# A change to a kernel

A Trainium2 kernel in raw Bass for eight cores. Each change is traced through the code before it is run; then its result is given, and at the end why.

## The inputs

From the reference program:

~~~python
D_MODEL = 1024
BATCH = 16
SEQ = 256
DEPTH = 4
DEC_BATCH = 4
DEC_SEQ = 1024
PAST_LEN = 256
GRID_W = 64
N_MIXERS = 2
N_DIFF_LAYERS = (DEPTH + 1) // 2
N_NA_LAYERS = DEPTH // 2
DIFF_DK = 64
DIFF_DV = 2 * DIFF_DK
DIFF_HEADS = D_MODEL // (2 * DIFF_DK)
NA_DH = 64
NA_HEADS = D_MODEL // NA_DH
NA_KH_MAX = 8
NA_KW = 16
NA_QB_W = 16
NA_KB_W = NA_QB_W + NA_KW
D_FF = 4 * D_MODEL
ROPE_BASE = 10000.0
EPS = 1e-6
NEG_INF = -1e30
def setup_inputs(seed: int = 0) -> dict:
    key = jax.random.key(seed)
    ks = jax.random.split(key, 40)
    def nrm(k, shape, scale=1.0):
        return jax.random.normal(k, shape, jnp.float32) * scale
    D = D_MODEL
    return {
        "x_prompt": nrm(ks[0], (BATCH, SEQ, D)),
        "x_sample": nrm(ks[1], (DEC_BATCH, DEC_SEQ, D)),
        "cache_diff_k": nrm(ks[2], (DEC_BATCH, N_DIFF_LAYERS, PAST_LEN, DIFF_HEADS, 2 * DIFF_DK)),
        "cache_diff_v": nrm(ks[3], (DEC_BATCH, N_DIFF_LAYERS, PAST_LEN, DIFF_HEADS, DIFF_DV)),
        "cache_na_k": nrm(ks[4], (DEC_BATCH, N_NA_LAYERS, PAST_LEN, NA_HEADS, NA_DH)),
        "cache_na_v": nrm(ks[5], (DEC_BATCH, N_NA_LAYERS, PAST_LEN, NA_HEADS, NA_DH)),
        "c": nrm(ks[6], (DEC_BATCH, D)),
        "c_ctx": nrm(ks[7], (D,)),
        "w_ada": nrm(ks[8], (DEPTH, D, 6 * D), 0.5 * D ** -0.5),
        "b_ada": nrm(ks[9], (DEPTH, 6 * D), 0.01),
        "norm_mix_g": 1.0 + nrm(ks[10], (DEPTH, D), 0.02),
        "norm_mlp_g": 1.0 + nrm(ks[11], (DEPTH, D), 0.02),
        "w_fc1": nrm(ks[12], (DEPTH, D, D_FF), D ** -0.5),
        "w_fc2": nrm(ks[13], (DEPTH, D_FF, D), D_FF ** -0.5),
        "w_qkv_diff": nrm(ks[14], (N_DIFF_LAYERS, D, 3 * D), D ** -0.5),
        "w_o_diff": nrm(ks[15], (N_DIFF_LAYERS, DIFF_HEADS * DIFF_DV, D), (DIFF_HEADS * DIFF_DV) ** -0.5),
        "q_norm_diff_g": 1.0 + nrm(ks[16], (N_DIFF_LAYERS, DIFF_DK), 0.02),
        "k_norm_diff_g": 1.0 + nrm(ks[17], (N_DIFF_LAYERS, DIFF_DK), 0.02),
        "lambda_q1": nrm(ks[18], (N_DIFF_LAYERS, DIFF_DK), 0.1),
        "lambda_k1": nrm(ks[19], (N_DIFF_LAYERS, DIFF_DK), 0.1),
        "lambda_q2": nrm(ks[20], (N_DIFF_LAYERS, DIFF_DK), 0.1),
        "lambda_k2": nrm(ks[21], (N_DIFF_LAYERS, DIFF_DK), 0.1),
        "subln_g": 1.0 + nrm(ks[22], (N_DIFF_LAYERS, DIFF_DV), 0.02),
        "w_qkv_na": nrm(ks[23], (N_NA_LAYERS, D, 3 * D), D ** -0.5),
        "w_o_na": nrm(ks[24], (N_NA_LAYERS, NA_HEADS * NA_DH, D), (NA_HEADS * NA_DH) ** -0.5),
        "q_norm_na_g": 1.0 + nrm(ks[25], (N_NA_LAYERS, NA_DH), 0.02),
        "k_norm_na_g": 1.0 + nrm(ks[26], (N_NA_LAYERS, NA_DH), 0.02),
        "rel_bias_na": nrm(ks[27], (N_NA_LAYERS, NA_HEADS, 2 * NA_KH_MAX - 1, 2 * NA_KW - 1), 0.1),
    }
~~~

## The kernel

This version passes the check below. Parts that the changes do not touch are left out, as marked.

~~~python
import math
from contextlib import ExitStack
import numpy as np
import concourse.bass as bass
import concourse.mybir as mybir
from concourse.bass_utils import run_bass_kernel_spmd
F32 = mybir.dt.float32
BF16 = mybir.dt.bfloat16
AF = mybir.ActivationFunctionType
ALU = mybir.AluOpType
AX = mybir.AxisListType
D = 1024
NT = 1024
DEPTH = 4
L_CTX = 256
EPS = 1e-6
MASKED = -30000.0
N_CORES = 8
NS = 4
def is_na(l):
    return l % 2 == 1
def spread(groups, extra):
    out = []
    for i, g in enumerate(groups):
        out += g + extra.get(i, [])
    return out
def late_norm(l, w, start):
    got = {start: [("nsq", l, w, 7, 1), ("nrs", l, w, 1)]}
    for i in range(4):
        got[start + 1 + i] = [("nap", l, w, 2 * i, 1), ("nap", l, w, 2 * i + 1, 1)]
    return got
def proj_order(l):
    groups, back = [], []
    for j in range(4):
        for hf in range(2):
            for i in range(2):
                for X in range(2):
                    g = (l, X, 2 * j + i, hf)
                    items = [("qk",) + g]
                    back.append(g)
                    if len(back) >= 2:
                        items.append(("qn",) + back[-2])
                        if is_na(l):
                            items.append(("qf",) + back[-2])
                        elif len(back) >= 3:
                            items.append(("qf",) + back[-3])
                    groups.append(items)
                groups.append([("v", l, j // 2, hf * 4 + (j % 2) * 2 + i)])
    tail = [("qn",) + back[-1]]
    tail += [("qf",) + back[-1]] if is_na(l) else [("qf",) + back[-2], ("qf",) + back[-1]]
    extra = late_norm(l, 0, 0) if l > 0 else {0: [("nrs", l, 0, 1)], **{
        1 + i: [("nap", l, 0, 2 * i, 1), ("nap", l, 0, 2 * i + 1, 1)] for i in range(4)}}
    if l == 0:
        for i in range(4):
            extra[12 + 8 * i] = extra.get(12 + 8 * i, []) + [("ada", 0, 4 + i)]
    if is_na(l):
        tail.append(("vex", l))
    return [("ones", l)] + spread(groups, extra) + tail
def diff_order(l):
    ada = [("ada", 0, s) for s in range(8, 12)] + [("ada", 1, s) for s in range(12)] if l == 0 else \
        [("ada", l + 1, s) for s in range(12)]
    tiles = [(u, kb) for u in range(16) for kb in range(10)]
    out = [("ds", l) + tiles[0], ("ds", l) + tiles[1]]
    for n, (u, kb) in enumerate(tiles):
        out.append(("dv", l, u, kb))
        if n + 2 < len(tiles):
            out.append(("ds", l) + tiles[n + 2])
        if kb == 1 and u < len(ada):
            out.append(ada[u])
        if u > 0 and kb in (1, 3, 6):
            out.append(("de", l, u - 1, {1: 1, 3: 2, 6: 3}[kb]))
        if kb == 9:
            out.append(("de", l, u, 0))
    return out, [[("de", l, 15, 1)], [("de", l, 15, 2)], [("de", l, 15, 3)]]
# ... lines 75 to 82 left out
    for n, it in enumerate(stream):
# ... lines 84 to 93 left out
    groups = [[("o", l, m, hf)] for hf in range(2) for m in range(8)]
    extra = {}
    for i, items in enumerate(late):
        extra[i] = list(items)
    for n in range(16):
        m, hf = n % 8, n // 8
        if (m, hf) != (7, 1):
            extra[n + 2 if n < 14 else 15] = extra.get(n + 2 if n < 14 else 15, []) + [("nsq", l, 1, m, hf)]
    extra[9] = extra[9] + [("nrs", l, 1, 0)]
# ... lines 103 to 105 left out
def mlp_order(l):
    pairs = [(s, hf) for s in (0, 1) for hf in (0,)] + [(s, 1) for s in (0, 1)]
    pairs += [(s, hf) for s in range(2, 8) for hf in range(2)]
    groups = [[("f1", l, 4 * s + m4, hf)] for s, hf in pairs for m4 in range(4)]
    extra = late_norm(l, 1, 0)
    if l + 1 < DEPTH and not is_na(l + 1):
        ada = [("ada", l + 1, s) for s in range(6, 12)]
    elif l + 2 < DEPTH and not is_na(l + 2):
        ada = [("ada", l + 2, s) for s in range(6)]
    else:
        ada = []
    for i, it in enumerate(ada):
        extra[20 + 8 * i] = [it]
    out = spread(groups, extra)
    if l + 1 < DEPTH:
        out.append(("modd", l + 1, 0))
    if l + 1 < DEPTH and is_na(l + 1):
        out += [("bt", l + 1, u) for u in range(2)]
    elif l + 1 < DEPTH:
        out.append(("tab", l + 1))
    parts = [(m, hf, q) for m in range(8) for hf in range(2) for q in range(4)]
    for m, hf, q in parts:
        out.append(("f2", l, m, hf, q))
        if l + 1 < DEPTH and q == 1 and (m, hf) != (0, 0):
            pm, phf = (m, 0) if hf == 1 else (m - 1, 1)
            out.append(("nsq", l + 1, 0, pm, phf))
            if (pm, phf) == (7, 0):
                out.append(("nrs", l + 1, 0, 0))
                out += [("nap", l + 1, 0, c, 0) for c in range(8)]
        if l + 1 == DEPTH and q == 3:
            out.append(("y", m, hf))
    return out
def whole_order():
    out = [("ada", 0, s) for s in range(4)]
    out += [("nsq", 0, 0, c, hf) for hf in range(2) for c in range(8)]
    out += [("modd", 0, 0), ("nrs", 0, 0, 0)] + [("nap", 0, 0, c, 0) for c in range(8)] + [("tab", 0)]
    for l in range(DEPTH):
        out += proj_order(l)
        att, late = na_order(l) if is_na(l) else diff_order(l)
        out += att + o_order(l, late) + mlp_order(l)
    return with_loads(out)
def slab_key(it):
    kind = it[0]
# ... lines 149 to 163 left out
    for n, it in enumerate(order):
# ... lines 165 to 171 left out
    for n, it in enumerate(order):
# ... lines 173 to 178 left out
NA_PARTS = {
# ... lines 180 to 185 left out
def build_program():
    nc = bass.Bass("TRN2", target_bir_lowering=False)
    order = whole_order()
    seen, nth, at = {}, {}, {}
    for n, it in enumerate(order):
        nth[it] = seen.get(it[0], 0)
# ... lines 192 to 194 left out
    for it in order:
# ... lines 196 to 198 left out
    for n, it in enumerate(order):
# ... lines 200 to 211 left out
    ring_a = {it: n for n, it in enumerate(
        i for i in order if i[0] in ("qk", "v") or (i[0] == "ada" and i[1] == 0 and 4 <= i[2] < 8))}
    ring_a_items = sorted(ring_a, key=lambda k: ring_a[k])
    a_layer = [sum(1 for i in ring_a_items if i[0] in ("qk", "v") and i[1] < l or i[0] == "ada" and l > 0)
               for l in range(DEPTH + 1)]
    stream_na = {}
    for l in (1, 3):
        for it in order:
# ... lines 220 to 222 left out
    def count(kind, it):
        return sum(1 for k in order[:at[it]] if k[0] == kind)
    kth = {}
    for it in order:
        if it[0] == "qf" and it[2] == 1:
            kth[it[1:]] = len(kth)
    def diff_nth(it):
        return nth[it] - 32 * (it[1] // 2)
    ada_before = {it: count("ada", it) for it in order if it[0] in ("modd", "qk", "qn", "v", "de")}
    ot_before = {it: sum(1 for k in order[:at[it]] if k[0] == "de" and k[3] == 3) for it in order if it[0] == "ada"}
    CONST_SP, CONST_POOL = 16 * 8, 16 * 5
    def din(name, shape):
        return nc.dram_tensor(name, list(shape), F32, kind="ExternalInput").ap()
    def dout(name, shape):
        return nc.dram_tensor(name, list(shape), F32, kind="ExternalOutput").ap()
# ... lines 238 to 265 left out
    with es:
        def sb(name, shape, dt):
            return es.enter_context(nc.sbuf_tensor(name, list(shape), dt))
        def sem(name):
            return es.enter_context(nc.semaphore(name))
        xT = sb("xT_sb", (128, 8, NT), F32)
        hT = sb("hT", (128, 8 * NT), BF16)
# ... lines 273 to 279 left out
        V1n = work[:, 0:8448].rearrange("p (t h e) -> p t h e", t=8, h=16)
        Vsn = work[:, 8448:16896].rearrange("p (t h e) -> p t h e", t=8, h=16)
        kX = work[:, 16896:18944].rearrange("p (h c n) -> p h c n", h=2, c=8)
        kT = work[:, 18944:27136].rearrange("p (c t) -> p c t", c=8)
        PT = [work[:, 27136 + i * 1024:27136 + (i + 1) * 1024] for i in range(6)]
# ... lines 285 to 329 left out
        ps = es.enter_context(nc.psum_tensor("ps", [128, 4096], F32))
# ... lines 331 to 333 left out
        ada_mm, ada_ok, modv_ok = sem("ada_mm"), sem("ada_ok"), sem("modv_ok")
# ... lines 335 to 339 left out
        q_t1, q_t2, q_t3, q_fin, k_bf, k_st = (sem("q_t1"), sem("q_t2"), sem("q_t3"), sem("q_fin"), sem("k_bf"),
                                               [sem("k_st0"), sem("k_st1")])
        v_mm, v_act, v_bf, v_st = sem("v_mm"), sem("v_act"), sem("v_bf"), [sem("v_st0"), sem("v_st1")]
        vex_ld, vex_ok, bt_ld = sem("vex_ld"), sem("vex_ok"), [sem("bt_ld%d" % i) for i in range(4)]
        sd_mm, ex_d, av_d, ed_c, ed_u, ed_s, ed_t, ed_q, ed_ss, ed_ln, ed_rs, ed_on, ed_tr, ot_d = [
            sem(k) for k in ("sd_mm", "ex_d", "av_d", "ed_c", "ed_u", "ed_s", "ed_t", "ed_q", "ed_ss", "ed_ln", "ed_rs",
                             "ed_on", "ed_tr", "ot_d")]
# ... lines 347 to 349 left out
        f1_mm, f1_relu, f1_sq, f2_mm, f2_dve = [sem(k) for k in ("f1_mm", "f1_relu", "f1_sq", "f2_mm", "f2_dve")]
        y_st = sem("y_st")
        def half(hf):
            return slice(hf * 512, (hf + 1) * 512)
        def bank(b):
            return ps[:, b * 512:(b + 1) * 512]
        def acc_d(a):
            return ps[:, (4 + a // 3) * 512 + (a % 3) * 130:(4 + a // 3) * 512 + (a % 3) * 130 + 129]
        def accs_d(b):
            na = (3, 3, 2)[b]
            return ps[:, (4 + b) * 512:(4 + b) * 512 + na * 130].rearrange("p (a n) -> p a n", n=130)[:, :, 0:129]
        def nsq_slot(it):
            return nsb[nth[it] % 4]
        def slab(it):
            return slabs[slab_buf[slab_key(it)]]
        def ring_bank(it):
            n = ring_a[it] - a_layer[it[1]]
            return (0, 1, 2, 3, 6, 7)[n % 6] if is_na(it[1]) else n % 4
        def ada_bank(it):
            return ring_bank(it) if it in ring_a else 7
        block = es.enter_context(nc.Block())
        @block.sync
        def sync_program(e):
            e.dma_start(out=condT[:], in_=cond_d).then_inc(const_sp, 16)
            e.dma_start(out=xT[:, :, half(0)], in_=x_d[:, :, half(0)]).then_inc(x_ld[0], 16)
            e.dma_start(out=badaT[:], in_=b_ada_d).then_inc(const_sp, 16)
            e.dma_start(out=gnorm[:], in_=gnorm_d).then_inc(const_sp, 16)
            e.dma_start(out=qkg[:], in_=qkg_d).then_inc(const_sp, 16)
            e.dma_start(out=subg[:], in_=subg_d).then_inc(const_sp, 16)
            e.dma_start(out=lamv[:], in_=lamv_d).then_inc(const_sp, 16)
            e.dma_start(out=onesf[:], in_=ones_d[0:64, :]).then_inc(const_sp, 16)
            e.dma_start(out=flag[:], in_=flag1_d).then_inc(const_sp, 16)
            e.dma_start(out=xT[:, :, half(1)], in_=x_d[:, :, half(1)]).then_inc(x_ld[1], 16)
            for it in order:
                kind, n = it[0], nth[it]
                if kind == "tab":
                    if n >= 1:
                        e.wait_ge(add_n, 48)
                    e.dma_start(out=tab[0], in_=cos_d).then_inc(tab_ld, 16)
                    e.dma_start(out=tab[1], in_=sin_d).then_inc(tab_ld, 16)
                elif kind == "bt":
                    l, u = it[1:]
                    if u < 2:
                        e.wait_ge(q_t1, 32 * (l // 2 + 1))
                        e.wait_ge(q_t2, 32 * (l // 2 + 1))
                    elif u < 4:
                        e.wait_ge(q_mm, 32 * (l + 1))
                        e.wait_ge(v_mm, 16 * (l + 1))
                    else:
                        e.wait_ge(add_n, 3 * (16 * (l // 2) + u - 3))
                    e.dma_start(out=bt[u % 4], in_=bias_d[l // 2, u].rearrange("p (h n) -> p h n", h=2)) \
                        .then_inc(bt_ld[u % 4], 16)
                elif kind == "v":
                    l, s, t = it[1:]
                    e.wait_ge(v_act, n + 1)
                    e.dma_start(out=nv_d[l][t * 128:(t + 1) * 128, half(s)], in_=vst[n % 2][:]) \
                        .then_inc(v_st[n % 2], 16)
                elif kind == "qf" and it[2] == 1:
                    l, X, c, hf = it[1:]
                    kk = kth[it[1:]]
                    e.wait_ge(q_fin, n + 1)
                    e.dma_start(out=nk_d[l, c][:, half(hf)], in_=kst[kk % 2]).then_inc(k_st[kk % 2], 16)
                elif kind == "vex":
                    l = it[1]
                    e.wait_ge(v_bf, 16 * (l + 1))
                    e.wait_ge(ones_ok, l + 1)
                    for h in range(2):
                        for g in range(4):
                            for r in range(4):
                                src = r * 16 if h == 0 else 64 + r * 16 + 8
                                dst = g * 32 + r * 8
                                e.dma_start(out=Vsn[dst:dst + 8, 2 + h], in_=V1n[src:src + 8, 4 * (1 - h) + g]) \
                                    .then_inc(vex_ld, 16)
                elif kind == "y":
                    m, hf = it[1:]
                    e.wait_ge(f2_dve, 16 * (DEPTH - 1) + 2 * m + hf + 1)
                    e.dma_start(out=y_d[:, m, half(hf)], in_=xT[:, m, half(hf)]).then_inc(y_st, 16)
            e.wait_ge(v_st[0], 16 * 8 * DEPTH)
            e.wait_ge(v_st[1], 16 * 8 * DEPTH)
            e.wait_ge(k_st[0], 16 * 8 * DEPTH)
            e.wait_ge(k_st[1], 16 * 8 * DEPTH)
            e.wait_ge(y_st, 16 * 16)
        @block.gpsimd
        def pool_program(e):
            def slab_free(key):
# ... lines 435 to 437 left out
                if it[0] == "ada":
                    e.wait_ge(ada_mm, nth[it] + 1)
                elif it[0] == "qk":
                    e.wait_ge(q_mm, nth[it] + 1)
                elif it[0] == "v":
                    e.wait_ge(v_mm, nth[it] + 1)
                elif it[0] == "o":
                    e.wait_ge(o_mm, nth[it] + 1)
                elif it[0] == "f1":
                    e.wait_ge(f1_mm, nth[it] + 1)
                else:
                    e.wait_ge(f2_mm, 16 * it[1] + 2 * it[2] + 2)
            src_of = {"ada": w_ada_d, "qk": w_qk_d, "v": w_v_d, "o": w_o_d, "f1": w_fc1_d, "f2": w_fc2_d}
            for it in order:
# ... lines 452 to 501 left out
                elif kind == "qf" and it[2] == 1:
                    l, X, c, hf = it[1:]
                    src = kst[kth[it[1:]] % 2]
                    ins = e.tensor_copy(out=kT[:, c, half(hf)], in_=src)._wait_ge(q_fin, n + 1)
                    if is_na(l):
                        src = src.rearrange("p (g b r e) -> p g b r e", g=4, b=2, r=4)
                        src = src[:, :, 0, :, 0:8] if hf == 1 else src[:, :, 1, :, 8:16]
                        ins = e.tensor_copy(out=kX[:, 1 - hf, c].rearrange("p (g r e) -> p g r e", g=4, r=4), in_=src)
                    ins.then_inc(k_bf, 1)
                elif kind == "de" and it[3] == 1:
                    U = 16 * (it[1] // 2) + it[2]
# ... lines 513 to 517 left out
        def pe_program(e):
            def ring_free(it):
                a = ring_a[it]
                l = it[1]
                n = a - a_layer[l]
                if n < 4:
                    if l >= 1:
                        e.wait_ge(f2_dve, 16 * (l - 1) + 12 + n + 1)
                    return
                if is_na(l) and n < 6:
                    e.wait_ge(ada_ok, ada_before[it])
                    return
                old = ring_a_items[a - (6 if is_na(l) else 4)]
                if old[0] == "v":
                    e.wait_ge(v_act, nth[old] + 1)
                elif old[0] == "ada":
                    e.wait_ge(ada_ok, nth[old] + 1)
                elif is_na(l):
                    e.wait_ge(q_fin, nth[("qf",) + old[1:]] + 1)
                else:
                    e.wait_ge(q_t1, diff_nth(old) + 1)
            e.wait_ge(const_sp, CONST_SP)
            e.wait_ge(const_pool, CONST_POOL)
            e.wait_ge(lam_p, 4)
            e.matmul(ps[:, 7 * 512:7 * 512 + 4], onesf[:, :], lamp[:, :], start=True, stop=True).then_inc(lam_mm, 1)
            for it in order:
                kind, n = it[0], nth[it]
# ... lines 545 to 547 left out
                if kind == "ada":
                    b = ada_bank(it)
# ... lines 550 to 552 left out
                    if it in ring_a:
                        ring_free(it)
                    else:
                        if n >= 1:
                            e.wait_ge(ada_ok, n)
                        if ot_before[it]:
                            e.wait_ge(ot_d, ot_before[it])
# ... lines 560 to 574 left out
                elif kind == "qk":
# ... lines 576 to 578 left out
                    for kc in range(8):
                        if X == 0 and c == 0:
                            e.wait_ge(n_h, nth["nap", l, 0, kc, hf] + 1)
                        ins = e.matmul(bank(ring_bank(it)), slab(it)[:, kc * 512 + col:kc * 512 + col + 128],
                                       h3[:, kc, half(hf)], start=kc == 0, stop=kc == 7)
# ... lines 584 to 624 left out
                elif kind == "dv":
                    l, u, kb = it[1:]
                    c, hq = u // 2, u % 2
                    U = 16 * (l // 2) + u
# ... lines 629 to 634 left out
                    for a in range(8):
# ... lines 636 to 639 left out
                        V = V1d if own else Vsd
                        ins = e.matmul(acc_d(a), PT[n % 6][:, m * 512 + qb * 128:m * 512 + (qb + 1) * 128],
# ... lines 642 to 644 left out
                elif kind == "de" and it[3] == 3:
                    l, u = it[1:3]
                    U = 16 * (l // 2) + u
                    if U >= 1:
                        e.wait_ge(ot_d, U)
                    e.wait_ge(ada_ok, ada_before[it])
                    e.wait_ge(ed_on, U + 1)
                    for qb in range(4):
# ... lines 653 to 655 left out
                elif kind == "ns":
                    l, u, k = it[1:]
                    c, h = u // 2, u % 2
                    R = stream_na[it]
# ... lines 660 to 692 left out
                elif kind == "nv":
                    l, u, k = it[1:]
                    c, h = u // 2, u % 2
                    U = 16 * (l // 2) + u
# ... lines 697 to 702 left out
                    for p in range(2):
# ... lines 704 to 706 left out
                        for qb, col, w, blk, every in parts:
                            if blk == "c":
                                V = Vsn[:, k, 2 * c + p, 0:65]
                            elif blk == "ex":
                                V = Vsn[:, 2 + h, 2 * c + p, 0:65]
                            elif every:
                                V = V1n[:, 4 * h + int(blk[1]), 2 * c + p, 0:65]
                            else:
                                V = Vsn[:, 3 + 2 * h + int(blk[1]), 2 * c + p, 0:65]
                            orow = slice(0, 128) if w == 128 else (slice(64, 128) if h == 0 else slice(0, 64))
                            o0 = (6 + p) * 512 + qb * 66
                            ins = e.matmul(ps[orow, o0:o0 + 65], PT[n % 6][:, p * 512 + col:p * 512 + col + w], V,
# ... lines 719 to 721 left out
                elif kind == "nt":
                    l, u = it[1:]
                    U = 16 * (l // 2) + u
                    R = stream_na[it]
                    if R >= 3:
                        e.wait_ge(ex_n, nth[na_slot[l, R - 3]] + 1)
                    e.wait_ge(en_on, U + 1)
                    for qb in range(4):
# ... lines 730 to 749 left out
                elif kind == "f1":
# ... lines 751 to 755 left out
                    for kc in range(8):
                        if f == 0:
                            e.wait_ge(n_h, nth["nap", l, 1, kc, hf] + 1)
                        ins = e.matmul(bank(n % 4), slab(it)[:, kc * 512 + (f % 4) * 128:kc * 512 + (f % 4) * 128 + 128],
                                       h3[:, kc, half(hf)], start=kc == 0, stop=kc == 7)
                    ins.then_inc(f1_mm, 1)
                elif kind == "f2":
                    l, m, hf, q = it[1:]
                    g = 16 * l + 2 * m + hf
                    if q == 0:
                        if g % 16 < 4:
                            e.wait_ge(f1_relu, 64 * l + 60 + g % 4 + 1)
                        else:
                            e.wait_ge(f2_dve, g - 3)
                    for kc in range(8 * q, 8 * q + 8):
                        if m == 0:
                            e.wait_ge(f1_sq, nth["f1", l, kc, hf] + 1)
                        ins = e.matmul(bank(g % 4), slab(it)[:, kc * 128:(kc + 1) * 128], h1T[:, kc, half(hf)],
                                       start=kc == 0, stop=kc == 31)
                    if q == 3:
                        ins.then_inc(f2_mm, 1)
        @block.scalar
        def act_program(e):
            e.wait_ge(const_sp, CONST_SP)
            e.activation(out=scb[:], in_=condT[:], func=AF.Silu).then_inc(scb_ok, 1)
            e.activation(out=lame[:], in_=ps[:, 7 * 512:7 * 512 + 4], func=AF.Exp)._wait_ge(lam_mm, 1).then_inc(lam_e, 1)
            for it in order:
                kind, n = it[0], nth[it]
                if kind == "nsq":
                    l, w, c, hf = it[1:]
                    if w == 1:
                        e.wait_ge(o_dve, nth["o", l, c, hf] + 1)
                        if c == 0 and hf == 0 and not is_na(l):
                            e.wait_ge(ed_ss, 16 * (l // 2 + 1))
                    elif l == 0:
                        e.wait_ge(x_ld[hf], 16)
                    else:
                        e.wait_ge(f2_dve, 16 * (l - 1) + 2 * c + hf + 1)
                    if n >= 4:
                        e.wait_ge(n_mm, n - 3)
                    e.activation(out=nsq_slot(it), in_=xT[:, c, half(hf)], func=AF.Square).then_inc(n_sq, 1)
                elif kind == "nrs":
                    l, w, hf = it[1:]
                    e.activation(out=rsn[hf], in_=bank(4 + hf), func=AF.Ln, bias=EPS, scale=1.0 / D) \
                        ._wait_ge(n_mm, nth["nsq", l, w, 7, hf] + 1).then_inc(n_ln, 1)
                    e.activation(out=rsn[hf], in_=rsn[hf], func=AF.Exp, scale=-0.5) \
                        ._wait_ge(n_ln, n + 1).then_inc(n_rs, 1)
                elif kind == "nap":
                    l, w, c, hf = it[1:]
                    if c == 0 and hf == 0:
                        e.wait_ge(modv_ok, nth["modd", l, w] + 1)
                    e.activation(out=h3[:, c, half(hf)], in_=tw[n % 2][:], func=AF.Identity,
                                 bias=modT[:, l, w * 24 + c:w * 24 + c + 1],
# ... lines 809 to 833 left out
                elif kind == "ds":
                    l, u, kb = it[1:]
                    if n % 160 == 0:
                        e.wait_ge(q_fin, 32 * (l + 1))
                        e.wait_ge(k_bf, 16 * (l + 1))
                        e.wait_ge(k_st[0], 16 * 8 * (l + 1))
                        e.wait_ge(k_st[1], 16 * 8 * (l + 1))
                    if n >= 6:
                        e.wait_ge(av_d, n - 5)
                    e.activation(out=PT[n % 6], in_=ps[:, 1024 * (n % 2):1024 * (n % 2) + 1024], func=AF.Exp,
                                 scale=0.125)._wait_ge(sd_mm, n + 1).then_inc(ex_d, 1)
                elif kind == "de" and it[3] == 2:
                    U = 16 * (it[1] // 2) + it[2]
# ... lines 847 to 850 left out
                elif kind == "ns":
                    l, u, k = it[1:]
                    R = stream_na[it]
                    if R == 0:
                        e.wait_ge(k_st[0], 16 * 8 * (l + 1))
                        e.wait_ge(k_st[1], 16 * 8 * (l + 1))
                        e.wait_ge(k_bf, 16 * (l + 1))
                    if n >= 6:
# ... lines 859 to 861 left out
                    e.activation(out=PT[n % 6], in_=ps[:, 1024 * (R % 3):1024 * (R % 3) + 1024], func=AF.Exp) \
# ... lines 863 to 869 left out
        def dve_program(e):
            e.wait_ge(const_sp, CONST_SP)
            for i in range(2):
                for j in range(2):
                    e.tensor_tensor(out=lamp[:, 2 * i + j:2 * i + j + 1], in0=lamv[:, 4 * i + 2 * j:4 * i + 2 * j + 1],
                                    in1=lamv[:, 4 * i + 2 * j + 1:4 * i + 2 * j + 2], op=ALU.mult).then_inc(lam_p, 1)
            e.tensor_scalar(qg8[:], qkg[:, 8:10], 0.125, None, op0=ALU.mult).then_inc(small_ok, 1)
            for i in range(2):
                lam_init = 0.8 - 0.6 * math.exp(-0.3 * 2 * i)
# ... lines 879 to 884 left out
            for it in order:
                kind, n = it[0], nth[it]
                if kind == "ada":
                    l, s = it[1:]
                    b = ada_bank(it)
                    e.tensor_tensor(out=modT[:, l, 4 * s:4 * s + 4], in0=ps[:, b * 512:b * 512 + 4],
                                    in1=badaT[:, 48 * l + 4 * s:48 * l + 4 * s + 4], op=ALU.add) \
                        ._wait_ge(ada_mm, n + 1).then_inc(ada_ok, 1)
                elif kind == "modd":
                    l, w = it[1:]
                    e.wait_ge(ada_ok, ada_before[it])
                    e.scalar_tensor_tensor(out=modv[:, l, 8 * w:8 * w + 8], in0=modT[:, l, 24 * w + 8:24 * w + 16],
                                           scalar=1.0, in1=gnorm[:, 16 * l + 8 * w:16 * l + 8 * w + 8],
# ... lines 898 to 931 left out
                elif kind == "qf":
                    l, X, c, hf = it[1:]
                    if X == 1:
                        kk = kth[it[1:]]
                        if kk >= 2:
                            e.wait_ge(k_bf, kk - 1)
                            e.wait_ge(k_st[kk % 2], 16 * (kk // 2))
                        dst = kst[kk % 2]
                    else:
# ... lines 941 to 943 left out
                        e.scalar_tensor_tensor(out=dst, in0=bank(ring_bank(("qk", l, X, c, hf))), scalar=g,
                                               in1=rs[n % 2][:], op0=ALU.mult, op1=ALU.mult) \
# ... lines 946 to 951 left out
                elif kind == "vex":
                    l = it[1]
                    e.tensor_scalar(Vsn[:, 2:4], Vsn[:, 2:4], flag[:, 0:1], None, op0=ALU.mult) \
                        ._wait_ge(vex_ld, 16 * 32 * (l // 2 + 1)).then_inc(vex_ok, 1)
                elif kind == "de":
# ... lines 957 to 959 left out
                    U = 16 * i + u
# ... lines 961 to 998 left out
                elif kind == "ns" and it[3] >= 2:
                    l, u, k = it[1:]
                    R = stream_na[it]
# ... lines 1002 to 1006 left out
                elif kind == "ne":
                    l, u = it[1:]
                    U = 16 * (l // 2) + u
# ... lines 1010 to 1016 left out
                    O = ps[:, 3072:4096].rearrange("p (h n) -> p h n", h=2)[:, :, 0:264]
                    O = O.rearrange("p h (b n) -> p h b n", n=66)
# ... lines 1019 to 1023 left out
                elif kind == "nt":
                    l, u = it[1:]
                    U = 16 * (l // 2) + u
# ... lines 1027 to 1037 left out
                elif kind == "f2" and it[4] == 3:
                    l, m, hf, q = it[1:]
                    g = 16 * l + 2 * m + hf
                    e.scalar_tensor_tensor(out=xT[:, m, half(hf)], in0=bank(g % 4), scalar=modT[:, l, 40 + m:41 + m],
                                           in1=xT[:, m, half(hf)], op0=ALU.mult, op1=ALU.add) \
                        ._wait_ge(f2_mm, g + 1).then_inc(f2_dve, 1)
    return nc
def _const_tables():
# ... lines 1046 to 1060 left out
def _token_order():
    half, g, b, r, e = np.meshgrid(np.arange(2), np.arange(4), np.arange(2), np.arange(4), np.arange(16),
                                   indexing="ij")
    return ((4 * g + r) * 64 + 32 * half + 16 * b + e).reshape(-1)
def _rope_tables(tokens):
    n_freq = 16
    freqs = (np.float32(10000.0) ** (-np.arange(n_freq, dtype=np.float32) / np.float32(n_freq))).astype(np.float32)
    ang_row = (tokens // 64).astype(np.float32)[None, :] * freqs[:, None]
    ang_col = (tokens % 64).astype(np.float32)[None, :] * freqs[:, None]
    ang = np.zeros((128, NT), np.float32)
    for p in range(128):
        d = p % 64
        ang[p] = ang_row[d % 16] if d < 32 else ang_col[d % 16]
    return np.cos(ang).astype(np.float32), np.sin(ang).astype(np.float32)
def _bias_tables(rel):
# ... lines 1076 to 1078 left out
    dq = 4 * (q // 128 - 1) + (q % 64) // 16
    for half in range(2):
        kcol = (32 * half + 16 * (p // 64) + p % 16)[:, None]
        krow = ((p % 64) // 16)[:, None]
        qcol = (32 * half + 16 * ((q % 128) // 64) + q % 16)[None, :]
# ... lines 1084 to 1087 left out
        parts = [(128, dr >= -4), (512, dr <= 3)]
# ... lines 1089 to 1092 left out
        qrow2 = (4 * (n // 64) + (n % 64) // 16)[None, :]
        qcol2 = ((16 if half == 0 else 32) + n % 16)[None, :]
# ... lines 1095 to 1109 left out
_NC_CACHE = {}
def kernel(x_prompt, x_sample, cache_diff_k, cache_diff_v, cache_na_k, cache_na_v, c, c_ctx,
# ... lines 1112 to 1118 left out
    def col_t(v, ncol):
        return np.asarray(v, np.float32).reshape(ncol, 128).T
    def slabs_of(w, n):
        w = np.asarray(w, np.float32)
        k, m = w.shape[0] // 128, w.shape[1] // n
        return w.reshape(k, 128, n, m).transpose(2, 1, 0, 3).reshape(n, 128, k * m)
# ... lines 1125 to 1154 left out
    def chunks_t(x):
        return f(x.T.reshape(8, 128, NT).transpose(1, 0, 2))
# ... lines 1157 to 1179 left out
    R = res.results
    def tokens_of(y):
        return y.transpose(2, 1, 0).reshape(NT, D)
# ... lines 1183 to 1186 left out
    def gather(per_core, H):
        out = np.concatenate([a.reshape(2, 4, 256, D).transpose(1, 0, 2, 3) for a in per_core], axis=0)
        return np.ascontiguousarray(out.reshape(16, 2, 256, H, D // H)).astype(np.float32)
    nk = [R[4 + g]["nk"].transpose(0, 3, 1, 2).reshape(DEPTH, NT, D) for g in range(4)]
    nv = [R[4 + g]["nv"] for g in range(4)]
# ... lines 1192 to 1194 left out
~~~

## The check

Each version is built for the chip and then run in the instruction-level simulator with its race detector on. The run must end, and the outputs must be finite and agree with the reference within bounds. A version can fail by a data race, a semaphore race, a deadlock, NaN or inf, wrong values, a read of memory that it has not written, or a refusal by the build. The simulator fills memory that was never written with NaN and refuses most reads of bytes that still belong to an earlier tile.

## Change 1, to the kernel above

~~~diff
--- before.py
+++ after.py
@@ -31,40 +31,44 @@
     return got
 def proj_order(l):
     groups, back = [], []
+    vs = [("v", l, s, t) for s in range(2) for t in range(8)]
+    nv = [3, 3, 3, 3, 2, 2, 0, 0]
     for j in range(4):
-        for hf in range(2):
-            for i in range(2):
-                for X in range(2):
-                    g = (l, X, 2 * j + i, hf)
-                    items = [("qk",) + g]
-                    back.append(g)
-                    if len(back) >= 2:
-                        items.append(("qn",) + back[-2])
-                        if is_na(l):
-                            items.append(("qf",) + back[-2])
-                        elif len(back) >= 3:
-                            items.append(("qf",) + back[-3])
-                    groups.append(items)
-                groups.append([("v", l, j // 2, hf * 4 + (j % 2) * 2 + i)])
+        blocks = [[(X, i, hf) for X in (1, 0) for i in range(2)] for hf in range(2)]
+        if j == 3:
+            blocks = [[(X, i, hf) for hf in range(2) for i in range(2)] for X in (1, 0)]
+        for b, block in enumerate(blocks):
+            here = [vs.pop(0) for _ in range(nv[2 * j + b])]
+            for n, (X, i, hf) in enumerate(block):
+                g = (l, X, 2 * j + i, hf)
+                items = [("qk",) + g]
+                back.append(g)
+                if len(back) >= 2:
+                    items.append(("qn",) + back[-2])
+                    if is_na(l):
+                        items.append(("qf",) + back[-2])
+                    elif len(back) >= 3:
+                        items.append(("qf",) + back[-3])
+                groups.append(items)
+                if n >= 1 and here:
+                    groups.append([here.pop(0)])
     tail = [("qn",) + back[-1]]
     tail += [("qf",) + back[-1]] if is_na(l) else [("qf",) + back[-2], ("qf",) + back[-1]]
     extra = late_norm(l, 0, 0) if l > 0 else {0: [("nrs", l, 0, 1)], **{
         1 + i: [("nap", l, 0, 2 * i, 1), ("nap", l, 0, 2 * i + 1, 1)] for i in range(4)}}
-    if l == 0:
-        for i in range(4):
-            extra[12 + 8 * i] = extra.get(12 + 8 * i, []) + [("ada", 0, 4 + i)]
     if is_na(l):
-        tail.append(("vex", l))
+        extra[43] = [("vex", l)]
+        tail.append(("vxm", l))
     return [("ones", l)] + spread(groups, extra) + tail
 def diff_order(l):
-    ada = [("ada", 0, s) for s in range(8, 12)] + [("ada", 1, s) for s in range(12)] if l == 0 else \
+    ada = [("ada", 0, s) for s in range(4, 12)] + [("ada", 1, s) for s in range(4)] if l == 0 else \
         [("ada", l + 1, s) for s in range(12)]
     tiles = [(u, kb) for u in range(16) for kb in range(10)]
     out = [("ds", l) + tiles[0], ("ds", l) + tiles[1]]
     for n, (u, kb) in enumerate(tiles):
-        out.append(("dv", l, u, kb))
         if n + 2 < len(tiles):
             out.append(("ds", l) + tiles[n + 2])
+        out.append(("dv", l, u, kb))
         if kb == 1 and u < len(ada):
             out.append(ada[u])
         if u > 0 and kb in (1, 3, 6):
@@ -103,37 +107,36 @@
     for i in range(4):
         extra[10 + i] = extra[10 + i] + [("nap", l, 1, 2 * i, 0), ("nap", l, 1, 2 * i + 1, 0)]
     return [("modd", l, 1)] + spread(groups, extra)
+F2_ORDER = [(m, hf) for m in range(6) for hf in range(2)] + [(6, 0), (7, 0), (6, 1), (7, 1)]
 def mlp_order(l):
     pairs = [(s, hf) for s in (0, 1) for hf in (0,)] + [(s, 1) for s in (0, 1)]
     pairs += [(s, hf) for s in range(2, 8) for hf in range(2)]
     groups = [[("f1", l, 4 * s + m4, hf)] for s, hf in pairs for m4 in range(4)]
     extra = late_norm(l, 1, 0)
-    if l + 1 < DEPTH and not is_na(l + 1):
-        ada = [("ada", l + 1, s) for s in range(6, 12)]
-    elif l + 2 < DEPTH and not is_na(l + 2):
-        ada = [("ada", l + 2, s) for s in range(6)]
-    else:
-        ada = []
-    for i, it in enumerate(ada):
-        extra[20 + 8 * i] = [it]
+    ada = {0: [("ada", 1, s) for s in range(4, 12)], 1: [("ada", 2, s) for s in range(12)]}.get(l, [])
+    cut = len(ada) // 2
+    for i, it in enumerate(ada[:cut]):
+        extra[20 + 7 * i] = [it]
     out = spread(groups, extra)
-    if l + 1 < DEPTH:
-        out.append(("modd", l + 1, 0))
+    late_modd = [("modd", l + 1, 0)] if l + 1 < DEPTH else []
     if l + 1 < DEPTH and is_na(l + 1):
         out += [("bt", l + 1, u) for u in range(2)]
     elif l + 1 < DEPTH:
         out.append(("tab", l + 1))
-    parts = [(m, hf, q) for m in range(8) for hf in range(2) for q in range(4)]
-    for m, hf, q in parts:
-        out.append(("f2", l, m, hf, q))
-        if l + 1 < DEPTH and q == 1 and (m, hf) != (0, 0):
-            pm, phf = (m, 0) if hf == 1 else (m - 1, 1)
-            out.append(("nsq", l + 1, 0, pm, phf))
-            if (pm, phf) == (7, 0):
-                out.append(("nrs", l + 1, 0, 0))
-                out += [("nap", l + 1, 0, c, 0) for c in range(8)]
-        if l + 1 == DEPTH and q == 3:
-            out.append(("y", m, hf))
+    for g, (m, hf) in enumerate(F2_ORDER):
+        for q in range(4):
+            out.append(("f2", l, m, hf, q))
+            if l + 1 < DEPTH and q == 1 and g > 0:
+                pm, phf = F2_ORDER[g - 1]
+                out.append(("nsq", l + 1, 0, pm, phf))
+                if (pm, phf) == (7, 0):
+                    out += late_modd
+                    out.append(("nrs", l + 1, 0, 0))
+                    out += [("nap", l + 1, 0, c, 0) for c in range(8)]
+            if l + 1 == DEPTH and q == 3:
+                out.append(("y", m, hf))
+        if g % 2 == 1 and cut + g // 2 < len(ada):
+            out.append(ada[cut + g // 2])
     return out
 def whole_order():
     out = [("ada", 0, s) for s in range(4)]
@@ -209,11 +212,9 @@
             slab_buf[key], slab_before[key] = b, in_buf[b][-1]
             in_buf[b].append(key)
         slab_load[key] = len(in_buf[slab_buf[key]])
-    ring_a = {it: n for n, it in enumerate(
-        i for i in order if i[0] in ("qk", "v") or (i[0] == "ada" and i[1] == 0 and 4 <= i[2] < 8))}
+    ring_a = {it: n for n, it in enumerate(i for i in order if i[0] in ("qk", "v"))}
     ring_a_items = sorted(ring_a, key=lambda k: ring_a[k])
-    a_layer = [sum(1 for i in ring_a_items if i[0] in ("qk", "v") and i[1] < l or i[0] == "ada" and l > 0)
-               for l in range(DEPTH + 1)]
+    a_layer = [48 * l for l in range(DEPTH)]
     stream_na = {}
     for l in (1, 3):
         for it in order:
@@ -226,6 +227,8 @@
     for it in order:
         if it[0] == "qf" and it[2] == 1:
             kth[it[1:]] = len(kth)
+    def f2_n(l, m, hf):
+        return 16 * l + F2_ORDER.index((m, hf))
     def diff_nth(it):
         return nth[it] - 32 * (it[1] // 2)
     ada_before = {it: count("ada", it) for it in order if it[0] in ("modd", "qk", "qn", "v", "de")}
@@ -365,8 +368,6 @@
         def ring_bank(it):
             n = ring_a[it] - a_layer[it[1]]
             return (0, 1, 2, 3, 6, 7)[n % 6] if is_na(it[1]) else n % 4
-        def ada_bank(it):
-            return ring_bank(it) if it in ring_a else 7
         block = es.enter_context(nc.Block())
         @block.sync
         def sync_program(e):
@@ -414,15 +415,13 @@
                     e.wait_ge(v_bf, 16 * (l + 1))
                     e.wait_ge(ones_ok, l + 1)
                     for h in range(2):
+                        src = 0 if h == 0 else 96
                         for g in range(4):
-                            for r in range(4):
-                                src = r * 16 if h == 0 else 64 + r * 16 + 8
-                                dst = g * 32 + r * 8
-                                e.dma_start(out=Vsn[dst:dst + 8, 2 + h], in_=V1n[src:src + 8, 4 * (1 - h) + g]) \
-                                    .then_inc(vex_ld, 16)
+                            e.dma_start(out=Vsn[32 * g:32 * g + 32, 2 + h], in_=V1n[src:src + 32, 4 * (1 - h) + g]) \
+                                .then_inc(vex_ld, 16)
                 elif kind == "y":
                     m, hf = it[1:]
-                    e.wait_ge(f2_dve, 16 * (DEPTH - 1) + 2 * m + hf + 1)
+                    e.wait_ge(f2_dve, f2_n(DEPTH - 1, m, hf) + 1)
                     e.dma_start(out=y_d[:, m, half(hf)], in_=xT[:, m, half(hf)]).then_inc(y_st, 16)
             e.wait_ge(v_st[0], 16 * 8 * DEPTH)
             e.wait_ge(v_st[1], 16 * 8 * DEPTH)
@@ -446,7 +445,7 @@
                 elif it[0] == "f1":
                     e.wait_ge(f1_mm, nth[it] + 1)
                 else:
-                    e.wait_ge(f2_mm, 16 * it[1] + 2 * it[2] + 2)
+                    e.wait_ge(f2_mm, f2_n(it[1], it[2], 1) + 1)
             src_of = {"ada": w_ada_d, "qk": w_qk_d, "v": w_v_d, "o": w_o_d, "f1": w_fc1_d, "f2": w_fc2_d}
             for it in order:
                 kind, n = it[0], nth[it]
@@ -504,9 +503,8 @@
                     src = kst[kth[it[1:]] % 2]
                     ins = e.tensor_copy(out=kT[:, c, half(hf)], in_=src)._wait_ge(q_fin, n + 1)
                     if is_na(l):
-                        src = src.rearrange("p (g b r e) -> p g b r e", g=4, b=2, r=4)
-                        src = src[:, :, 0, :, 0:8] if hf == 1 else src[:, :, 1, :, 8:16]
-                        ins = e.tensor_copy(out=kX[:, 1 - hf, c].rearrange("p (g r e) -> p g r e", g=4, r=4), in_=src)
+                        src = src.rearrange("p (g s n) -> p g s n", g=4, s=4)[:, :, 0 if hf == 1 else 3]
+                        ins = e.tensor_copy(out=kX[:, 1 - hf, c].rearrange("p (g n) -> p g n", g=4), in_=src)
                     ins.then_inc(k_bf, 1)
                 elif kind == "de" and it[3] == 1:
                     U = 16 * (it[1] // 2) + it[2]
@@ -530,8 +528,6 @@
                 old = ring_a_items[a - (6 if is_na(l) else 4)]
                 if old[0] == "v":
                     e.wait_ge(v_act, nth[old] + 1)
-                elif old[0] == "ada":
-                    e.wait_ge(ada_ok, nth[old] + 1)
                 elif is_na(l):
                     e.wait_ge(q_fin, nth[("qf",) + old[1:]] + 1)
                 else:
@@ -546,17 +542,14 @@
                 if key is not None:
                     e.wait_ge(slab_ld[slab_buf[key]], 16 * slab_load[key])
                 if kind == "ada":
-                    b = ada_bank(it)
+                    b = 7
                     if n == 0:
                         e.wait_ge(scb_ok, 1)
                         e.wait_ge(lam_e, 1)
-                    if it in ring_a:
-                        ring_free(it)
                     else:
-                        if n >= 1:
-                            e.wait_ge(ada_ok, n)
-                        if ot_before[it]:
-                            e.wait_ge(ot_d, ot_before[it])
+                        e.wait_ge(ada_ok, n)
+                    if ot_before[it]:
+                        e.wait_ge(ot_d, ot_before[it])
                     for m in range(4):
                         for kc in range(8):
                             ins = e.matmul(ps[:, b * 512 + m:b * 512 + m + 1],
@@ -638,7 +631,7 @@
                             e.wait_ge(ed_c, 3 * (U - 1) + a // 3 + 1)
                         own = kb < 8 and kb // 2 == (4 * hq + qb) // 2
                         V = V1d if own else Vsd
-                        ins = e.matmul(acc_d(a), PT[n % 6][:, m * 512 + qb * 128:m * 512 + (qb + 1) * 128],
+                        ins = e.matmul(acc_d(a), PT[n % 160 % 6][:, m * 512 + qb * 128:m * 512 + (qb + 1) * 128],
                                        V[:, kb, c, 0:129], start=kb == 0 and a % 3 == 0, stop=kb == 9,
                                        skip_group_check=True)
                     ins.then_inc(av_d, 1)
@@ -715,7 +708,7 @@
                                 V = Vsn[:, 3 + 2 * h + int(blk[1]), 2 * c + p, 0:65]
                             orow = slice(0, 128) if w == 128 else (slice(64, 128) if h == 0 else slice(0, 64))
                             o0 = (6 + p) * 512 + qb * 66
-                            ins = e.matmul(ps[orow, o0:o0 + 65], PT[n % 6][:, p * 512 + col:p * 512 + col + w], V,
+                            ins = e.matmul(ps[orow, o0:o0 + 65], PT[n % 80 % 6][:, p * 512 + col:p * 512 + col + w], V,
                                            start=k == 0 and qb == 0, stop=k == 4 or (k == 3 and qb == 0 and w == 128),
                                            skip_group_check=True)
                     ins.then_inc(av_n, 1)
@@ -761,7 +754,7 @@
                     ins.then_inc(f1_mm, 1)
                 elif kind == "f2":
                     l, m, hf, q = it[1:]
-                    g = 16 * l + 2 * m + hf
+                    g = f2_n(l, m, hf)
                     if q == 0:
                         if g % 16 < 4:
                             e.wait_ge(f1_relu, 64 * l + 60 + g % 4 + 1)
@@ -790,7 +783,7 @@
                     elif l == 0:
                         e.wait_ge(x_ld[hf], 16)
                     else:
-                        e.wait_ge(f2_dve, 16 * (l - 1) + 2 * c + hf + 1)
+                        e.wait_ge(f2_dve, f2_n(l - 1, c, hf) + 1)
                     if n >= 4:
                         e.wait_ge(n_mm, n - 3)
                     e.activation(out=nsq_slot(it), in_=xT[:, c, half(hf)], func=AF.Square).then_inc(n_sq, 1)
@@ -836,11 +829,11 @@
                     if n % 160 == 0:
                         e.wait_ge(q_fin, 32 * (l + 1))
                         e.wait_ge(k_bf, 16 * (l + 1))
-                        e.wait_ge(k_st[0], 16 * 8 * (l + 1))
-                        e.wait_ge(k_st[1], 16 * 8 * (l + 1))
+                    if n % 160 in (4, 5):
+                        e.wait_ge(k_st[n % 160 - 4], 16 * 8 * (l + 1))
                     if n >= 6:
                         e.wait_ge(av_d, n - 5)
-                    e.activation(out=PT[n % 6], in_=ps[:, 1024 * (n % 2):1024 * (n % 2) + 1024], func=AF.Exp,
+                    e.activation(out=PT[n % 160 % 6], in_=ps[:, 1024 * (n % 2):1024 * (n % 2) + 1024], func=AF.Exp,
                                  scale=0.125)._wait_ge(sd_mm, n + 1).then_inc(ex_d, 1)
                 elif kind == "de" and it[3] == 2:
                     U = 16 * (it[1] // 2) + it[2]
@@ -852,14 +845,14 @@
                     l, u, k = it[1:]
                     R = stream_na[it]
                     if R == 0:
-                        e.wait_ge(k_st[0], 16 * 8 * (l + 1))
-                        e.wait_ge(k_st[1], 16 * 8 * (l + 1))
                         e.wait_ge(k_bf, 16 * (l + 1))
+                    if n % 80 in (4, 5):
+                        e.wait_ge(k_st[n % 80 - 4], 16 * 8 * (l + 1))
                     if n >= 6:
                         e.wait_ge(av_n, n - 5)
                     if k >= 2:
                         e.wait_ge(add_n, 3 * (16 * (l // 2) + u) + k - 1)
-                    e.activation(out=PT[n % 6], in_=ps[:, 1024 * (R % 3):1024 * (R % 3) + 1024], func=AF.Exp) \
+                    e.activation(out=PT[n % 80 % 6], in_=ps[:, 1024 * (R % 3):1024 * (R % 3) + 1024], func=AF.Exp) \
                         ._wait_ge(sn_mm, n + 1).then_inc(ex_n, 1)
                 elif kind == "f1":
                     if n >= 4:
@@ -886,7 +879,7 @@
                 kind, n = it[0], nth[it]
                 if kind == "ada":
                     l, s = it[1:]
-                    b = ada_bank(it)
+                    b = 7
                     e.tensor_tensor(out=modT[:, l, 4 * s:4 * s + 4], in0=ps[:, b * 512:b * 512 + 4],
                                     in1=badaT[:, 48 * l + 4 * s:48 * l + 4 * s + 4], op=ALU.add) \
                         ._wait_ge(ada_mm, n + 1).then_inc(ada_ok, 1)
@@ -949,10 +942,10 @@
                         e.wait_ge(q_rs, n + 1)
                         e.tensor_tensor(out=dst, in0=t2[r % 2], in1=rs[n % 2][:], op=ALU.mult) \
                             ._wait_ge(q_t3, r + 1).then_inc(q_fin, 1)
-                elif kind == "vex":
+                elif kind == "vxm":
                     l = it[1]
                     e.tensor_scalar(Vsn[:, 2:4], Vsn[:, 2:4], flag[:, 0:1], None, op0=ALU.mult) \
-                        ._wait_ge(vex_ld, 16 * 32 * (l // 2 + 1)).then_inc(vex_ok, 1)
+                        ._wait_ge(vex_ld, 16 * 8 * (l // 2 + 1)).then_inc(vex_ok, 1)
                 elif kind == "de":
                     l, u, part = it[1:]
                     c, hq = u // 2, u % 2
@@ -1037,7 +1030,7 @@
                         ._wait_ge(f1_relu, n + 1).then_inc(f1_sq, 1)
                 elif kind == "f2" and it[4] == 3:
                     l, m, hf, q = it[1:]
-                    g = 16 * l + 2 * m + hf
+                    g = f2_n(l, m, hf)
                     e.scalar_tensor_tensor(out=xT[:, m, half(hf)], in0=bank(g % 4), scalar=modT[:, l, 40 + m:41 + m],
                                            in1=xT[:, m, half(hf)], op0=ALU.mult, op1=ALU.add) \
                         ._wait_ge(f2_mm, g + 1).then_inc(f2_dve, 1)
@@ -1059,9 +1052,9 @@
             swap[m] = m - 16
     return ident, ones, bones, rr, swap
 def _token_order():
-    half, g, b, r, e = np.meshgrid(np.arange(2), np.arange(4), np.arange(2), np.arange(4), np.arange(16),
+    half, g, b, r, e = np.meshgrid(np.arange(2), np.arange(4), np.arange(4), np.arange(4), np.arange(8),
                                    indexing="ij")
-    return ((4 * g + r) * 64 + 32 * half + 16 * b + e).reshape(-1)
+    return ((4 * g + r) * 64 + 32 * half + 8 * b + e).reshape(-1)
 def _rope_tables(tokens):
     n_freq = 16
     freqs = (np.float32(10000.0) ** (-np.arange(n_freq, dtype=np.float32) / np.float32(n_freq))).astype(np.float32)
@@ -1076,11 +1069,11 @@
     p = np.arange(128)
     out = np.full((2, 16, 128, 2, 1024), MASKED, np.float32)
     q = np.arange(384)
-    dq = 4 * (q // 128 - 1) + (q % 64) // 16
+    dq = 4 * (q // 128 - 1) + (q % 32) // 8
     for half in range(2):
-        kcol = (32 * half + 16 * (p // 64) + p % 16)[:, None]
-        krow = ((p % 64) // 16)[:, None]
-        qcol = (32 * half + 16 * ((q % 128) // 64) + q % 16)[None, :]
+        kcol = (32 * half + 8 * (p // 32) + p % 8)[:, None]
+        krow = ((p % 32) // 8)[:, None]
+        qcol = (32 * half + 8 * ((q % 128) // 32) + q % 8)[None, :]
         cs = np.clip(qcol - 8, 0, 48)
         colok = (kcol >= cs) & (kcol < cs + 16)
         dr = krow - dq[None, :]
@@ -1090,8 +1083,8 @@
         xrow = (p2 // 8)[:, None]
         xcol = ((32 if half == 0 else 24) + p2 % 8)[:, None]
         n = np.arange(256)
-        qrow2 = (4 * (n // 64) + (n % 64) // 16)[None, :]
-        qcol2 = ((16 if half == 0 else 32) + n % 16)[None, :]
+        qrow2 = (4 * (n // 64) + (n % 32) // 8)[None, :]
+        qcol2 = ((16 if half == 0 else 32) + 8 * ((n % 64) // 32) + n % 8)[None, :]
         cs2 = np.clip(qcol2 - 8, 0, 48)
         rs2 = np.clip(qrow2 - 4, 0, 8)
         okx = (xcol >= cs2) & (xcol < cs2 + 16) & (xrow >= rs2) & (xrow < rs2 + 8)
~~~

### Trace

1. The diff, hunk by hunk.
   - `proj_order`: K (X=1) now precedes Q (X=0), the 16 `v` items are redistributed, the `ada` items are removed, and `vex` moves to group 43 with a new `vxm` in the tail.
   - `diff_order`: `ds` n+2 precedes `dv` n, and the `ada` list is shifted.
   - `mlp_order`: adds `F2_ORDER`, splits `ada`, and emits `modd` late.
   - `ring_a`, `a_layer`, `f2_n`: ring indices and `f2_dve`/`f2_mm` counts. `ada_bank` goes; `ada` always uses bank 7.
   - `vex` DMAs: 8 of 32 partitions instead of 32 of 8. `kX` copy: new token split.
   - `PT` slots: `n % 160 % 6` and `n % 80 % 6`; the `k_st` waits move to tiles 4 and 5.
   - `vxm` takes over the flag multiply. `_token_order` and `_bias_tables` use 8-column strips.

2. Projection schedule. `nv = [3, 3, 3, 3, 2, 2, 0, 0]` sums to 16, so `vs` is exhausted exactly. Blocks with 3 `v` items have 7 groups and those with 2 have 6: 28 + 12 = 40, and j=3 adds 8, giving 48 groups. `vex` at group 43 follows the last `v`, in block 5. The ring total per layer is 32 + 16 = 48, matching `a_layer = [48 * l ...]`; only indices 0 to 3 are ever used as `it[1]`.

3. First groups. For j=0, `blocks` uses `for X in (1, 0) for i in range(2)`. Block hf=0 gives qk(l,1,0,0), qk(l,1,1,0), a `v`, qk(l,0,0,0), a `v`, qk(l,0,1,0), a `v`. Before the change the first was qk(l,0,0,0).

4. Who orders the first qk behind its input? PE's loop reads `h3[:, kc, half(hf)]`, and its wait is `if X == 0 and c == 0: e.wait_ge(n_h, nth["nap", l, 0, kc, hf] + 1)`. The condition is not in the diff. For (l,1,0,0) X is 1, so all eight matmuls are issued with no `n_h` wait. The `h3` bytes are written by ACT in `nap` (`e.activation(out=h3[:, c, half(hf)], ...)`).

5. Could another PE wait imply it? At l=0 the items before it, besides `ld`, are `ada`, `nsq`, `modd`, `nrs`, `nap`, `tab` and `ones`. PE's `ada` waits concern `scb_ok`, `lam_e`, `ada_ok` and `ot_d`. The `nsq` matmuls come before `nrs`, which waits on `n_mm` from PE, so PE is upstream of the norm there. The slab wait `e.wait_ge(slab_ld[...])` counts a weight DMA, whose Pool wait is on a PE count. `ring_free` at n < 4 and l = 0 returns without a wait. Lines 576 to 578 are left out, but the explicit guard three lines below is the only `n_h` wait printed for qk, and three lines must hold at least the unpacking of `it` and `col`.

6. Is the overlap real on the machine? For hf=0, ACT runs Ln, Exp and then eight Identity activations, each also fed by a `tw` from DVE. PE only needs its slab, which Pool can load early. The skill page on the architecture says engines run in parallel and meet only through semaphores, so at l=0 nothing holds PE back. At l=0 the bytes of `hT` have no earlier writer among the printed lines, so PE may also read unwritten memory. The same hole exists at (l,1,0,1): its four hf=1 `nap` groups precede it in the list, but list order is not a wait across engines. The later `X == 0 and c == 0` item waits too late for (l,1,0,hf) and (l,1,1,hf).

7. `v` items: v(l,0,0) now comes before any X=0 item. Whether the `v` branch waits on `n_h` is in left-out lines, so nothing is concluded.

8. `ds` before `dv`: `ds` n+2 writes the score bank pair n%2, whose reader is exp n; `dv` n needs exp n as well. Of PE's counts, ACT's exp n waits on `sd_mm` n+1 and `av_d` n-5, both issued before `ds` n+2 on PE, so this swap closes no cycle: no deadlock from it.

9. `PT` renumbering. At n=160 the slot is 0, whose last diff tile before it is 156; `av_d >= 155` does not cover it alone. However, `q_fin >= 96` is awaited at n%160==0, and the qf chain of layer 2 depends on PE work issued after layer 0's `dv`. TensorE matmuls complete in program order by the skill page on that engine, so tile 156 is finished. NA slots with `n % 80` behave alike, through `k_bf`.

10. `k_st` at tiles 4 and 5: slots 4 and 5 are the ones delayed, suggesting that `kst` shares them; that layout is left out. Tiles 0 to 3 keep `k_bf`, and in the diff layers `q_fin`, without `k_st`.

11. `F2_ORDER`: the last four are (6,0),(7,0),(6,1),(7,1), indices 12 to 15, banks 0 to 3. `ring_free`'s `16*(l-1)+12+n+1` still names the last use of bank n. The slab release for m uses (m,1): indices 14 and 15 for m=6 and 7, each the later half. `nsq`(7,0) comes at q==1 of g=14, after (7,0) is done at g=13, then `modd` and `nap` follow.

12. `ada` coverage: l=0 places (1,4..7) among the f1 groups and (1,8..11) after g=1,3,5,7, so (1,0..5) precede `modd` at g=14. For l=1, (2,6..11) end at g=11. Layer 0's second `modd` follows `diff_order`, which holds (0,4..11). Closed.

13. Layout: a block now has four 8-column strips of 32 tokens. The `vex` sources 0 and 96 are strips 0 and 3 of the other half, destination row 32g+8r+e, matching `p2 // 8` and `p2 % 8` and the `kX` order g, r, e. `qcol2` for half 0 starts at column 16, strips 2 and 3, agreeing with `orow` 64 to 128. The `vex_ld` target 16*8 per NA layer matches 8 DMAs. Numbers are consistent.

14. Weighing: the one fault found is the missing order between ACT's `nap` writes and the first K matmuls' reads of `hT`, present for both halves at layer 0 and for hf=1 in every layer. An unwritten read or NaN at layer 0 is a possible consequence of the same hole, depending on timing; the missing order exists on any schedule. The forecast is a reported data race on `hT`.

Verdict before the run: it fails with a data race (chance of passing: 5 in 100).

### Result

The version read memory that it had not written, or went out of bounds.

~~~text
RuntimeError: Attempt to read data for sbuf tensor hT (id: 7) accessed memory that's uninitialized
~~~

## Trying a fix

Step 4 found this fault: the uninitialized `hT` (id: 7) in the message is what `h3[:, kc, half(hf)]` reads in the first K item. The `n_h` wait must sit on `X == 1 and c == 0`, now the first reader of each half.

~~~diff
--- before.py
+++ after.py
@@ -571,5 +571,5 @@
                     col = (c % 2) * 128 + X * 256
                     for kc in range(8):
-                        if X == 0 and c == 0:
+                        if X == 1 and c == 0:
                             e.wait_ge(n_h, nth["nap", l, 0, kc, hf] + 1)
                         ins = e.matmul(bank(ring_bank(it)), slab(it)[:, kc * 512 + col:kc * 512 + col + 128],
~~~

Item (l,1,0,hf) comes first in each half, so its eight waits also cover the later Q items on PE, and the `v` items too. The hf=1 `nap` items are listed after groups 0 to 4, before that half's first K at group 7, so no cycle appears. The semaphore's counts do not change. The remaining risk is a second fault in left-out lines, such as slab release, the `v` branch or the `kst` overlay. Chance of passing: 80 in 100.

The patched version passed the check.

The run confirms that the eight waits on the first K group remove the unwritten read, with no other fault reported; the patched version was not run on a chip. It cures the fault and gives up nothing of the change. The forecast's "listed after groups 0 to 4" is false: the hf=1 `nap` items follow groups 1 to 4. Its cover of the `v` items rests on left-out lines. That `h3` is a view of `hT` is in left-out lines too; the patch, which moves only this guard, bears it out.

## Why change 1 failed

The rule that decides is from the Trainium skill's page on the architecture: engines run in parallel and are ordered only through semaphores, so a place in `order` gives PE no wait on ACT. Before the change (l,0,0,hf) was the first projection item of each token half, and its `n_h` waits covered the later items through PE's program order. The change put (l,1,0,hf) first and left the guard on `X == 0 and c == 0`. A chip could be harmed too: stale or arbitrary `hT` contents could enter K at layer 0, and possibly the previous layer's activations later (not run).

The trace in hindsight. The forecast was wrong in its letter; steps 4 to 6 reached the cause. Step 14 went wrong: "an unwritten read or NaN at layer 0 is a possible consequence" was ranked below a race report, because "the missing order exists on any schedule". Step 6 had already noted that `hT` has no earlier writer among the printed lines. The eight hf=0 `nap` outputs come through `nrs`, DVE's `tw` and ACT in turn, so PE can read kc=0 before the first of them is written. The stated check refuses such a read, so at layer 0 it was the first failure to expect.

Step 9 holds: at n = 160 the wait `av_d >= 155` covers only tiles 0 to 154, and `q_fin >= 96` shows tile 156 of the earlier layer done through PE's program order. The patched version keeps that renumbering, and its run showed no second fault.

To carry over. When a change reorders which item comes first in a stream, check every wait conditioned on the old first item. If the unguarded read is of a buffer with no earlier writer, and the reader can run ahead of the producer, expect an unwritten-read stop before a race report.
